# Final combine and output RMS norm split between the tensor engine and the vector engine, with the expert loop's last gathers trimmed

A Trainium2 kernel in raw Bass, reviewed for correctness before it was run.

## The reference

~~~python
import jax, jax.numpy as jnp
from jax import lax
import numpy as np
D_MODEL = 1024
BATCH = 1
SEQ = 512
DEPTH = 1
DEC_BATCH = 8
DEC_SEQ = 8
PAST_LEN = 4096
PAGE_SIZE = 128
D_MIX = D_MODEL
D_A = D_MIX // 2
D_B = D_MIX - D_A
GROUP_DIM = 64
N_GROUPS_A = D_A // GROUP_DIM
N_GROUPS_B = D_B // GROUP_DIM
CONV_A = 3
CONV_B = 31
IN_COLS = 3 * D_A + 2 * D_B
N_EXPERT_GROUPS = 4
EXPERTS_PER_GROUP = 8
N_EXPERTS = N_EXPERT_GROUPS * EXPERTS_PER_GROUP
TOP_K_FINE = 2
D_EXPERT = D_MODEL // 4
RMS_EPS = 1e-6
LN_EPS = 1e-5
kernel_name = "hymba_conv_hier_moe_step"
def _rmsnorm(x, g):
    xf = x.astype(jnp.float32)
    y = xf * lax.rsqrt(jnp.mean(xf * xf, axis=-1, keepdims=True) + RMS_EPS)
    return (y * g.astype(jnp.float32)).astype(x.dtype)
def _layernorm(x, g, b):
    xf = x.astype(jnp.float32)
    mu = jnp.mean(xf, axis=-1, keepdims=True)
    var = jnp.mean(jnp.square(xf - mu), axis=-1, keepdims=True)
    y = (xf - mu) * lax.rsqrt(var + LN_EPS)
    return (y * g.astype(jnp.float32) + b.astype(jnp.float32)).astype(x.dtype)
def _causal_dwconv(u_pad, w):
    c = u_pad.shape[-1]
    return lax.conv_general_dilated(
        u_pad, w[:, None, :].astype(u_pad.dtype), window_strides=(1,), padding='VALID',
        dimension_numbers=('NWC', 'WIO', 'NWC'), feature_group_count=c)
def _hier_moe(h, w_coarse, b_coarse, w_fine, b_fine, w_gate, w_up, w_down):
    n, t_len, d = h.shape
    t = h.reshape(n * t_len, d)
    coarse_logits = (t @ w_coarse).astype(jnp.float32) + b_coarse.astype(jnp.float32)
    coarse_prob = jax.nn.softmax(coarse_logits, axis=-1)
    grp = jnp.argmax(coarse_logits, axis=-1)
    p_grp = jnp.take_along_axis(coarse_prob, grp[:, None], axis=-1)
    fine_logits = jnp.einsum('td,gde->tge', t, w_fine).astype(jnp.float32) + b_fine.astype(jnp.float32)
    fine_sel = jnp.take_along_axis(fine_logits, grp[:, None, None], axis=1)[:, 0]
    top_v, top_i = lax.top_k(fine_sel, TOP_K_FINE)
    p_exp = jax.nn.softmax(top_v, axis=-1) * p_grp
    expert_idx = grp[:, None] * EXPERTS_PER_GROUP + top_i
    combine = jnp.sum(jax.nn.one_hot(expert_idx, N_EXPERTS, dtype=jnp.float32) * p_exp[..., None], axis=1)
    out = jnp.zeros((n * t_len, d), jnp.float32)
    for e in range(N_EXPERTS):
        hid = jax.nn.silu(t @ w_gate[e]) * (t @ w_up[e])
        out = out + combine[:, e:e + 1] * (hid @ w_down[e]).astype(jnp.float32)
    return out.astype(h.dtype).reshape(n, t_len, d)
def _layer(x, prev_a, prev_b, g_mix, w_in, conv_a_w, conv_b_w, conv_b_bias, ln_g, ln_b, w_out,
           g_ffn, w_coarse, b_coarse, w_fine, b_fine, w_gate, w_up, w_down):
    h = _rmsnorm(x, g_mix)
    proj = h @ w_in
    b_a = proj[..., :D_A]
    c_a = proj[..., D_A:2 * D_A]
    v_a = proj[..., 2 * D_A:3 * D_A]
    v_b = proj[..., 3 * D_A:3 * D_A + D_B]
    g_b = proj[..., 3 * D_A + D_B:]
    u_pad = jnp.concatenate([prev_a.astype(x.dtype), c_a * v_a], axis=1)
    z_a = b_a * _causal_dwconv(u_pad, conv_a_w)
    new_a = u_pad[:, -(CONV_A - 1):]
    g_pad = jnp.concatenate([prev_b.astype(x.dtype), v_b * jax.nn.sigmoid(g_b)], axis=1)
    z_b = _causal_dwconv(g_pad, conv_b_w) + conv_b_bias
    z_b = jax.nn.silu(_layernorm(z_b, ln_g, ln_b))
    new_b = g_pad[:, -(CONV_B - 1):]
    x = x + jnp.concatenate([z_a, z_b], axis=-1) @ w_out
    x = x + _hier_moe(_rmsnorm(x, g_ffn), w_coarse, b_coarse, w_fine, b_fine, w_gate, w_up, w_down)
    return x, new_a, new_b
def setup_inputs(seed: int = 0) -> dict:
    key = jax.random.key(seed)
    ks = jax.random.split(key, 24)
    f32 = jnp.float32
    nrm = lambda k, shape, s: jax.random.normal(k, shape, f32) * s
    return {
        "x_prompt": nrm(ks[0], (BATCH, SEQ, D_MODEL), 1.0),
        "x_sample": nrm(ks[1], (DEC_BATCH, DEC_SEQ, D_MODEL), 1.0),
        "state_conv_a": nrm(ks[2], (DEPTH, DEC_BATCH, CONV_A - 1, D_A), 1.0),
        "state_conv_b": nrm(ks[3], (DEPTH, DEC_BATCH, CONV_B - 1, D_B), 1.0),
        "g_mix": 1.0 + nrm(ks[4], (DEPTH, D_MODEL), 0.02),
        "w_in": nrm(ks[5], (DEPTH, D_MODEL, IN_COLS), D_MODEL ** -0.5),
        "conv_a_w": nrm(ks[6], (DEPTH, CONV_A, D_A), CONV_A ** -0.5),
        "conv_b_w": nrm(ks[7], (DEPTH, CONV_B, D_B), CONV_B ** -0.5),
        "conv_b_bias": nrm(ks[8], (DEPTH, D_B), 0.02),
        "ln_g": 1.0 + nrm(ks[9], (DEPTH, D_B), 0.02),
        "ln_b": nrm(ks[10], (DEPTH, D_B), 0.02),
        "w_out": nrm(ks[11], (DEPTH, D_MIX, D_MODEL), D_MIX ** -0.5),
        "g_ffn": 1.0 + nrm(ks[12], (DEPTH, D_MODEL), 0.02),
        "w_coarse": nrm(ks[13], (DEPTH, D_MODEL, N_EXPERT_GROUPS), D_MODEL ** -0.5),
        "b_coarse": nrm(ks[14], (DEPTH, N_EXPERT_GROUPS), 0.01),
        "w_fine": nrm(ks[15], (DEPTH, N_EXPERT_GROUPS, D_MODEL, EXPERTS_PER_GROUP), D_MODEL ** -0.5),
        "b_fine": nrm(ks[16], (DEPTH, N_EXPERT_GROUPS, EXPERTS_PER_GROUP), 0.01),
        "w_gate": nrm(ks[17], (DEPTH, N_EXPERTS, D_MODEL, D_EXPERT), D_MODEL ** -0.5),
        "w_up": nrm(ks[18], (DEPTH, N_EXPERTS, D_MODEL, D_EXPERT), D_MODEL ** -0.5),
        "w_down": nrm(ks[19], (DEPTH, N_EXPERTS, D_EXPERT, D_MODEL), D_EXPERT ** -0.5),
        "g_final": 1.0 + nrm(ks[20], (D_MODEL,), 0.02),
    }
def reference(x_prompt, x_sample, state_conv_a, state_conv_b, g_mix, w_in, conv_a_w, conv_b_w,
              conv_b_bias, ln_g, ln_b, w_out, g_ffn, w_coarse, b_coarse, w_fine, b_fine,
              w_gate, w_up, w_down, g_final):
    xp, xs = x_prompt, x_sample
    na_p, nb_p, na_s, nb_s = [], [], [], []
    for l in range(DEPTH):
        params = (g_mix[l], w_in[l], conv_a_w[l], conv_b_w[l], conv_b_bias[l], ln_g[l], ln_b[l],
                  w_out[l], g_ffn[l], w_coarse[l], b_coarse[l], w_fine[l], b_fine[l],
                  w_gate[l], w_up[l], w_down[l])
        zero_a = jnp.zeros((xp.shape[0], CONV_A - 1, D_A), xp.dtype)
        zero_b = jnp.zeros((xp.shape[0], CONV_B - 1, D_B), xp.dtype)
        xp, a_p, b_p = _layer(xp, zero_a, zero_b, *params)
        xs, a_s, b_s = _layer(xs, state_conv_a[l], state_conv_b[l], *params)
        na_p.append(a_p); nb_p.append(b_p); na_s.append(a_s); nb_s.append(b_s)
    y_prompt = _rmsnorm(xp, g_final)
    y_sample = _rmsnorm(xs, g_final)
    new_conv_a_prompt = jnp.stack(na_p, axis=0)
    new_conv_b_prompt = jnp.stack(nb_p, axis=0)
    new_conv_a_sample = jnp.stack(na_s, axis=0)
    new_conv_b_sample = jnp.stack(nb_s, axis=0)
    return (y_prompt, y_sample, new_conv_a_prompt, new_conv_b_prompt, new_conv_a_sample, new_conv_b_sample)
_drawn_inputs = setup_inputs
def setup_inputs(seed=0):
    import zlib
    import numpy as np
    out = dict(_drawn_inputs(seed))
    spreads = {}
    factors = {'conv_b_bias': 3.144,
     'ln_g': 8.981,
     'ln_b': 3.759,
     'b_coarse': 11.549,
     'b_fine': 13.663,
     'g_final': 25.722,
     'g_ffn': 3.09}
    for name, (base, spread) in spreads.items():
        noise = np.random.default_rng([zlib.crc32(name.encode()), seed]).standard_normal(out[name].shape)
        drawn = base * np.exp(spread * noise) if base else spread * noise
        out[name] = __import__('jax').numpy.asarray(drawn.astype(out[name].dtype))
    for name, factor in factors.items():
        out[name] = (out[name] * factor).astype(out[name].dtype)
    return out
~~~

## The kernel before

This version passed the check below.

Parts that the change does not touch are left out, as marked.

~~~python
import concourse.bass as bass
from concourse import mybir
from contextlib import ExitStack
D = 1024
P = 128
KC = D // P
SEQ = 512
NS, SL = 8, 8
NTOK = SEQ + NS * SL
NT = (NTOK + P - 1) // P
TROWS = [min(P, NTOK - t * P) for t in range(NT)]
CUT = [slice(0, 2 * P), slice(2 * P, NTOK)]
LEN = [2 * P, NTOK - 2 * P]
DA = 512
CC = DA // P
KA, KB = 3, 31
HA, HB = KA - 1, KB - 1
UA = HA + SEQ + NS * (HA + SL)
UB = HB + SEQ + NS * (HB + SL)
SA, SB = HA + SEQ, HB + SEQ
WA, WB = HA + SL, HB + SL
NG, EG = 4, 8
NE = NG * EG
F = 256
T = 64
NSLOT = 6
WR = 2 * NG + NE
NEVER = -3.0e38
NPAIR = NE // 2
NBLK = NPAIR + NE + (2 * NTOK - NE * (T // 2 + 1)) // T
NIDX = NBLK + 4
PAD = 2048
QR = NS * HB // 2
XN_DVE = 4
RMS_EPS, LN_EPS = 1e-6, 1e-5
def build_step(nc, a, out):
    fp32, bf16, fp16 = mybir.dt.float32, mybir.dt.bfloat16, mybir.dt.float16
    i32, u32 = mybir.dt.int32, mybir.dt.uint32
    ALU = mybir.AluOpType
    ACT = mybir.ActivationFunctionType
    AX = mybir.AxisListType
    y_prompt, y_sample, na_p, nb_p, na_s, nb_s = out
    ctx = ExitStack()
    with ctx:
        def sb(name, shape, dt=fp32):
            return ctx.enter_context(nc.sbuf_tensor(name, shape, dt))
        def sem(name):
            return ctx.enter_context(nc.semaphore(name))
        h2_dram = nc.dram_tensor("h2_rows", (NTOK, D), fp32, kind="Internal").ap()
        y_dram = nc.dram_tensor("y_rows", (2 * NTOK, D), fp32, kind="Internal").ap()
        y_half = y_dram.rearrange("r (h d) -> (r h) d", h=2)
        PART = KC * F
        RX = sb("region_x", [P, NT * D])
        RH = sb("region_h", [P, NT * D])
        RW = sb("region_w", [P, 5 * KC * DA])
        SLOT0 = sb("slot0", [P, 3 * PART])
# ... lines 57 to 60 left out
        hT = RH[:, 0:KC * NTOK].rearrange("p (k n) -> p k n", k=KC)
        x1 = RH[:, :].rearrange("p (t d) -> p t d", t=NT)
        SEC = KC * DA
        sec = {n: RW[:, i * SEC:(i + 1) * SEC].rearrange("p (k n) -> p k n", k=KC)
               for i, n in enumerate(["vb", "gb", "c", "va", "b"])}
        w_out_sb = RW[:, 0:2 * SEC].rearrange("p (k n) -> p k n", k=KC)
        places = [(SLOT0, 0, SLOT0, 2 * PART),
# ... lines 68 to 86 left out
        gffn = ub_t[:, 0:D]
        gfin = ub_t[:, 0:D]
        stage = [RX[0:T, 0:D], RX[T:P, 0:D]]
        xT = z_t[:, 2 * PART:2 * PART + KC * T].rearrange("p (k n) -> p k n", k=KC)
        yblk = [ua_t[:, 3 * P + b * D // 2:3 * P + (b + 1) * D // 2] for b in range(2)]
        sg_m = ua_t[:, 0:P]
        hid = ua_t[:, P:2 * P]
        hidT = ua_t[:, 2 * P:3 * P]
        yg = [[(SLOT0 if k == 0 else RW)[:, t * D:(t + 1) * D] for t in range(NT)] for k in range(2)]
        ident = sb("ident", [P, P])
        lnmean = sb("lnmean", [P, P])
        before = sb("before", [P, P], bf16)
        onesb = sb("onesb", [P, P], bf16)
        pst = sb("pst", [P, DA])
        prow = pst[0:KB + KA + 3, :]
        grow = sb("grow", [2 * KC, P])
        par = sb("par", [P, CC * (KB + KA + 3)])
        gains = sb("gains", [P, 2 * KC])
        gmix, gffn_k = gains[:, 0:KC], gains[:, KC:2 * KC]
        sa_rows = sb("sa_rows", [NS * HA, DA])
        sb_rows = sb("sb_rows", [P, 2 * DA])
        st_b = sb_rows
        xrow = sb_rows[0:T, :]
        st_p = pst
        hist_b = sb("hist_b", [P, CC * NS * HB])[:, :].rearrange("p (c n) -> p c n", c=CC)
        hist_a = sb("hist_a", [P, CC * NS * HA])[:, :].rearrange("p (c n) -> p c n", c=CC)
        wr = sb("wr", [P, KC * WR])
        rbias = sb("rbias", [P, WR])
        small = sb("small", [P, 64])
        lg = sb("lg", [P, NT * WR])
        RTW = 900
        rt = sb("rt", [P, RTW])
        rti = sb("rti", [P, 160], i32)
        rtu = sb("rtu", [P, 32 + 8 * NT], u32)
        maskb = sb("maskb", [P, NT * NE], bf16)
        gidx = sb("gidx", [T, NIDX], u32)
        sidx = sb("sidx", [P, NIDX], u32)
        gcol = sb("gcol", [T, 2], u32)
        scol = sb("scol", [P, 2], u32)
        bound = sb("bound", [1, NE + 4], i32)
        PAIRS, ODD, LASTP = NE + 1, NE + 2, NE + 3
        eps_rms, eps_ln = small[:, 60:61], small[:, 61:62]
        carry = sb("carry", [P, 4])[:, :]
        NCON = 22 + 2 * CC
        NP = KB + KA + 3
        parv = par[:, :].rearrange("p (c n) -> p c n", c=CC)
# ... lines 133 to 136 left out
        ps = [ctx.enter_context(nc.psum_tensor(f"bank{i}", [P, 512], fp32)) for i in range(8)]
# ... lines 138 to 150 left out
        s_sq1 = sem("s_sq1")
        s_rms1, s_rms2, s_rms3, s_lnsd = sem("s_rms1"), sem("s_rms2"), sem("s_rms3"), sem("s_lnsd")
        s_xn = sem("s_xn")
        s_xT = sem("s_xT")
# ... lines 155 to 198 left out
        s_tab = sem("s_tab")
        s_route = sem("s_route")
        s_gi = sem("s_gi")
        s_si = sem("s_si")
        s_stage = sem("s_stage")
        s_gath = [sem(f"s_gath{b}") for b in range(2)]
        s_xt_ps = sem("s_xt_ps")
        s_xt = sem("s_xt")
        s_gu = sem("s_gu")
        s_silu = sem("s_silu")
        s_hid = sem("s_hid")
        s_hT_ps = sem("s_hT_ps")
        s_hidT = sem("s_hidT")
        s_down = sem("s_down")
        s_yc = sem("s_yc")
        s_ysc = [sem(f"s_ysc{b}") for b in range(2)]
        s_mv = sem("s_mv")
        s_wexp = [[sem(f"s_wexp{i}_{n}") for n in ("gate", "up", "down")] for i in range(NSLOT)]
        s_yg = [[sem(f"s_yg{k}_{t}") for t in range(NT)] for k in range(2)]
        s_sq3 = sem("s_sq3")
        s_fin1, s_fin = sem("s_fin1"), sem("s_fin")
        s_rstd3, s_scaled = sem("s_rstd3"), sem("s_scaled")
        s_norm = [sem(f"s_norm{t}") for t in range(NT)]
        s_out = sem("s_out")
        at = [0]
        def col(n):
            at[0] += n
            return rt[:, at[0] - n:at[0]]
        iota32, iotaq, rplace = col(NE), col(NBLK), col(P)
        iota16, groupof = col(NPAIR), col(NE)
        row_f = col(2 * NT)
        halfp = col(1)
        pgr, ngm, w12 = col(NT), col(NT), col(2 * NT)
        sbase = col(NE)
        pfx = [col(16 + NE), col(16 + NE)]
        pick2 = col(4 * NE)
        v8 = col(8 * NT)
        e4, barred, masked, dlt = col(NG * NT), col(NE), col(NE), col(NT)
        mark = col(2)
        low32, sgn, sgnq, lower = col(2 * NT), col(2 * NT), col(2 * NT), col(2 * NT)
        rankf, rplf = col(2 * NT), col(2 * NT)
        blkf = col(2 * NT)
        assert at[0] <= RTW
# ... lines 242 to 270 left out
        def _(sp):
# ... lines 272 to 274 left out
            def load_x(t):
                sp.dma_start(x_in[0:TROWS[t], t, :], rows_of(t)).then_inc(s_x[t], 16)
            cols = {"b": 0, "c": 1, "va": 2, "vb": 3, "gb": 4}
            w_in = a["w_in"][0].rearrange("(k p) n -> p k n", p=P)
            def load_vb(lo, hi, done):
                sp.dma_start(sec["vb"][:, lo:hi, :], w_in[:, lo:hi, cols["vb"] * DA:(cols["vb"] + 1) * DA]).then_inc(done, 16)
            for t in range(2):
                load_x(t)
# ... lines 283 to 321 left out
            for t in range(NT):
                sp.dma_start(x1[0:TROWS[t], t, :], rows_of(t)).then_inc(s_xr, 16)
            sp.wait_ge(s_cb, 1)
            load_part(0, 2, 0)
# ... lines 326 to 358 left out
            odd = sp.value_load(bound[0:1, ODD:ODD + 1], min_val=0, max_val=1)
            sp.wait_ge(s_ysc[1], pairs * 16)
            sp.wait_ge(s_ysc[0], (pairs + odd) * 16)
            for t in range(NT):
                for k in range(2):
                    sp.dma_start(yg[k][t][0:TROWS[t], :], y_dram[k * NTOK + t * P:k * NTOK + t * P + TROWS[t], :])\
                      .then_inc(s_yg[k][t], 16)
            for t in range(NT):
                dst = y_prompt[0, t * P:(t + 1) * P, :] if t < NT - 1 else y_sample.rearrange("s l d -> (s l) d")
                sp.wait_ge(s_norm[t], 1)
                sp.dma_start(dst, x1[0:TROWS[t], t, :]).then_inc(s_out, 16)
            sp.wait_ge(s_hout, 16 * 5)
            sp.wait_ge(s_out, 16 * NT)
        @block.scalar
        def _(act):
            def rms(at, n, t, squared, done):
                act.wait_ge(squared, t + 1)
                nc.scalar.activation(small[0:n, at + 24 + t:at + 25 + t], small[0:n, at + t:at + t + 1], ACT.Sqrt,
                                     scale=1.0 / D, bias=eps_rms[0:n, :]).then_inc(done, 1)
            for i, name in enumerate(("g_mix", "g_ffn")):
                act.dma_start(grow[i * KC:(i + 1) * KC, :], a[name][0].rearrange("(k p) -> k p", p=P)).then_inc(s_gmix, 16)
# ... lines 380 to 382 left out
            for t in range(NT):
# ... lines 384 to 387 left out
                nc.scalar.activation(sqj[0:n, :], x_in[0:n, t, :], ACT.Square,
                                     accum_out=small[0:n, t:t + 1]).then_inc(s_sq1, 1)
                rms(0, n, t, s_sq1, s_rms1)
            for t in range(XN_DVE, NT):
# ... lines 392 to 419 left out
            for c in range(CC):
# ... lines 421 to 424 left out
                if c == 1:
                    act.wait_ge(s_hist, 3)
                    nc.scalar.activation(st_p[0:HB, :], ps[6][0:HB, :], ACT.Copy)
                    nc.scalar.activation(st_b[0:QR, 0:DA], ps[7][0:QR, :], ACT.Copy).then_inc(s_histc, 1)
                if c == 3:
                    act.wait_ge(s_var, 1)
                    for j in range(2):
                        nc.scalar.activation(rs[:, CUT[j]], ps[6 + j][:, 0:LEN[j]], ACT.Sqrt, bias=eps_ln).then_inc(s_lnsd, 1)
                if c:
                    act.wait_ge(s_za, c)
                evac(2 * CC + 3 * c + 2, 2, st[4], ACT.Copy)
                if c == 1:
                    act.wait_ge(s_hist, 4)
                    nc.scalar.activation(st_b[0:QR, DA:2 * DA], ps[6][0:QR, :], ACT.Copy).then_inc(s_histc, 1)
                if c == 2:
                    for k in range(CC):
                        act.wait_ge(s_dev, k + 1)
                        nc.scalar.activation(sq[:, k, :], z[:, CC + k, :], ACT.Square).then_inc(s_sqb, 1)
            for j in range(2):
                for k in range(CC):
                    act.wait_ge(s_zn, j * CC + k + 1)
                    nc.scalar.activation(z[:, CC + k, CUT[j]], z[:, CC + k, CUT[j]], ACT.Silu,
                                         scale=parv[:, k, KB + KA + 1:KB + KA + 2],
                                         bias=parv[:, k, KB + KA + 2:KB + KA + 3]).then_inc(s_zb, 1)
            act.wait_ge(s_var, 1)
            act.dma_start(gffn, a["g_ffn"].to_broadcast([P, D])).then_inc(s_gf, 16)
            for t in range(NT):
                n = TROWS[t]
                act.wait_ge(s_x1, 2 * t + 2)
                if t >= 2:
                    act.wait_ge(s_h2d[t % 2], 16 * (t // 2))
                nc.scalar.activation(h2[0:n, t % 2, :], x1[0:n, t, :], ACT.Square,
                                     accum_out=small[0:n, 8 + t:9 + t]).then_inc(s_sq2, 1)
                rms(8, n, t, s_sq2, s_rms2)
                if t:
                    act.wait_ge(s_lg, t)
                for j in range(2):
                    act.wait_ge(s_x1t, 2 * t + j + 1)
                    nc.scalar.activation(x1T[:, 4 * j:4 * j + 4, 0:n],
                                         ps[4 + j][:, 0:4 * n].rearrange("p (k n) -> p k n", k=4), ACT.Copy)\
                      .then_inc(s_x1T, 1)
                act.wait_ge(s_h2, t + 1)
                act.dma_start(h2_dram[t * P:t * P + n, :], h2[0:n, t % 2, :]).then_inc(s_h2d[t % 2], 16)
            act.wait_ge(s_histc, 4)
            act.dma_start(gfin, a["g_final"].rearrange("(l d) -> l d", l=1).to_broadcast([P, D])).then_inc(s_gfin, 16)
            act.dma_start(nb_p[0, 0], st_p[0:HB, :]).then_inc(s_hout, 16)
            act.dma_start(na_s[0].rearrange("s j c -> (s j) c"), st_p[32:32 + NS * HA, :]).then_inc(s_hout, 16)
# ... lines 472 to 478 left out
            act.wait_ge(s_tab, 1)
            pairs = act.value_load(bound[0:1, PAIRS:PAIRS + 1], min_val=NPAIR // 2, max_val=NBLK // 2)
            odd = act.value_load(bound[0:1, ODD:ODD + 1], min_val=0, max_val=1)
            def tokens_out(n):
                act.wait_ge(s_xt_ps, n)
                nc.scalar.activation(xT[:, :, :].rearrange("p k n -> p (k n)"), ps[0][:, :], ACT.Copy).then_inc(s_xt, 1)
            def block_of(q, b):
                act.wait_ge(s_gu, q * 2 + (b + 1))
                nc.scalar.activation(sg_m, ps[1][:, 0:P], ACT.Silu).then_inc(s_silu, 1)
                tokens_out(q * 2 + (b + 2))
                act.wait_ge(s_down, q * 2 + (b + 1))
                if not isinstance(q, int):
                    act.wait_ge(s_ysc[b], q * 16)
                nc.scalar.activation(yblk[b], ps[3][:, :], ACT.Copy).then_inc(s_yc, 1)
            tokens_out(1)
            for b in range(2):
                block_of(0, b)
            with act.Fori(1, pairs) as q:
                for b in range(2):
                    block_of(q, b)
            with act.If(odd > 0):
                block_of(pairs, 0)
            nc.scalar.activation(small[:, 62:63], eps_rms, ACT.Sqrt)
            for t in range(NT):
                n = TROWS[t]
                act.wait_ge(s_fin, t + 1)
                nc.scalar.activation(yg[0][t][0:n, :], x1[0:n, t, :], ACT.Square,
                                     accum_out=small[0:n, 16 + t:17 + t]).then_inc(s_sq3, 1)
                rms(16, n, t, s_sq3, s_rms3)
                if t < NT - 1:
                    act.wait_ge(s_rstd3, t + 1)
                    nc.scalar.activation(x1[0:n, t, :], x1[0:n, t, :], ACT.Copy,
                                         scale=small[0:n, 40 + t:41 + t]).then_inc(s_scaled, 1)
        @block.gpsimd
        def _(pool):
            pool.memset(eps_rms, RMS_EPS).then_inc(s_eps, 1)
            pool.memset(ident[:, :], 0.0).then_inc(s_const0, 1)
            pool.memset(before[:, :], 1.0).then_inc(s_const0, 1)
            pool.memset(lnmean[:, :], 1.0 / DA).then_inc(s_const, 1)
            pool.memset(onesb[:, :], 1.0).then_inc(s_const, 1)
            for c in range(CC):
                pool.memset(ub[:, c, 0:HB], 0.0).then_inc(s_const, 1)
                pool.memset(ua[:, c, 0:HA], 0.0).then_inc(s_const, 1)
            pool.memset(lg[:, :], 0.0).then_inc(s_const, 1)
            pool.memset(rbias[:, NG:2 * NG], NEVER).then_inc(s_const, 1)
            pool.memset(wrv[:, :, NG:2 * NG], 0.0).then_inc(s_const, 1)
            pool.memset(carry, 0.0).then_inc(s_const, 1)
            pool.memset(nbi[:, 0:16], 0).then_inc(s_const, 1)
            for v in pfx:
                pool.memset(v[:, 0:16], 0.0).then_inc(s_const, 1)
            pool.memset(bound[0:1, 0:1], 0).then_inc(s_const, 1)
            pool.memset(gidx[:, NBLK:NIDX], PAD).then_inc(s_const, 1)
            pool.memset(eps_ln, LN_EPS).then_inc(s_const, 1)
            H = T // 4
            halves = rplace.rearrange("p (k h a b) -> p k h a b", k=2, h=2, a=H)
            rows_lower, rows_upper = halves[:, :, 0, :, :], halves[:, :, 1, :, :]
            for v, pat, base, mul in ((iota32, [[1, NE]], 0, 0), (iotaq, [[1, NBLK]], 1, 0),
# ... lines 536 to 540 left out
                pool.iota(v, pattern=pat, base=base, channel_multiplier=mul,
                          allow_small_or_imprecise_dtypes=True).then_inc(s_const, 1)
            pool.wait_ge(s_const0, 2)
            pool.affine_select(out=ident[:, :], in_=ident[:, :], compare_op=ALU.not_equal, fill=1.0,
                               base=0, pattern=[[-1, P]], channel_multiplier=1).then_inc(s_const, 1)
            pool.affine_select(out=before[:, :], in_=before[:, :], compare_op=ALU.is_gt, fill=0.0,
# ... lines 547 to 562 left out
            for c in range(CC):
# ... lines 564 to 572 left out
                if c:
                    pool.wait_ge(s_za, c)
                pool.tensor_scalar(tA[:, 0:n3], ua[:, c, 0:n3], wA(c, 0), None, ALU.mult).then_inc(s_pa, 1)
                pool.tensor_scalar(tB[:, 0:n3], ua[:, c, 1:1 + n3], wA(c, 1), None, ALU.mult).then_inc(s_pa, 1)
                pool.wait_ge(s_pa, base + 2)
                pool.tensor_tensor(tA[:, 0:n3], tA[:, 0:n3], tB[:, 0:n3], ALU.add).then_inc(s_pa, 1)
                pool.wait_ge(s_pa, base + 3)
                pool.tensor_scalar(tB[:, 0:n3], ua[:, c, 2:2 + n3], wA(c, 2), None, ALU.mult).then_inc(s_pa, 1)
                pool.wait_ge(s_pa, base + 4)
                pool.tensor_tensor(tA[:, 0:n3], tA[:, 0:n3], tB[:, 0:n3], ALU.add).then_inc(s_pa, 1)
# ... lines 583 to 597 left out
            def fetch(b, rows):
                pool.indirect_dma_start(stage[b], None, h2_dram[:, :],
                                        bass.IndirectOffsetOnAxis(ap=rows, axis=0),
                                        bounds_check=NTOK - 1, oob_is_err=False).then_inc(s_gath[b], 16)
            for b in range(2):
                fetch(b, gidx[:, b:b + 1])
            pairs = pool.value_load(bound[0:1, PAIRS:PAIRS + 1], min_val=NPAIR // 2, max_val=NBLK // 2)
            odd = pool.value_load(bound[0:1, ODD:ODD + 1], min_val=0, max_val=1)
            def gather(g, b):
                pool.tensor_copy(gcol[:, b:b + 1], gidx[:, bass.ds(g, 1)]).then_inc(s_gi, 1)
                pool.wait_ge(s_gi, g - 1)
                pool.tensor_tensor(carry[:, 0:1], carry[:, 1:2], carry[:, 1:2], ALU.add)
                fetch(b, gcol[:, b:b + 1])
            def scatter(g, b):
                pool.wait_ge(s_yc, g + 2)
                pool.tensor_copy(scol[:, b:b + 1], sidx[:, bass.ds(g, 1)]).then_inc(s_si, 1)
                pool.wait_ge(s_si, g + 1)
                pool.tensor_tensor(carry[:, 2:3], carry[:, 1:2], carry[:, 1:2], ALU.add)
                pool.indirect_dma_start(y_half, bass.IndirectOffsetOnAxis(ap=scol[:, b:b + 1], axis=0),
                                        yblk[b], None,
                                        bounds_check=4 * NTOK - 1, oob_is_err=False).then_inc(s_ysc[b], 16)
            for g in range(2, 4):
                pool.wait_ge(s_mv, g - 1)
                gather(g, g % 2)
            with pool.Fori(0, pairs) as h:
                for b in range(2):
                    pool.wait_ge(s_mv, h * 2 + (b + 3))
                    gather(h * 2 + (b + 4), b)
                    scatter(h * 2 + b, b)
            with pool.If(odd > 0):
                scatter(pairs * 2, 0)
            for t in range(NT - 1):
                pool.wait_ge(s_scaled, t + 1)
                pool.tensor_tensor(x1[:, t, :], x1[:, t, :], gfin, ALU.mult).then_inc(s_norm[t], 1)
        @block.vector
        def _(dve):
            done = [0]
            def link(ins):
                done[0] += 1
                ins.then_inc(s_dve, 1)
                dve.wait_ge(s_dve, done[0])
            dve.wait_ge(s_const, NCON)
            nc.vector.tensor_copy(row_f, rowi)
            link(nc.vector.tensor_scalar(nblki, parti, T.bit_length() - 1, None, ALU.arith_shift_right))
            link(nc.vector.tensor_copy(halfp, nblki))
            def rstd(at, n, t):
                c = small[0:n, at + 24 + t:at + 25 + t]
                link(nc.vector.reciprocal(c, c))
            def gain_in(t):
                n = TROWS[t]
                dve.wait_ge(s_xT, t + 1)
                for j in range(2):
                    ins = nc.vector.tensor_tensor(hT[:, 4 * j:4 * j + 4, t * P:t * P + n],
                                                  ps[4 + 2 * (t % 2) + j][:, 0:4 * n].rearrange("p (k n) -> p k n", k=4),
                                                  gmix[:, 4 * j:4 * j + 4].unsqueeze(2).to_broadcast([P, 4, n]), ALU.mult)
                ins.then_inc(s_hT, 1)
            def norm_in(t):
                n = TROWS[t]
                dve.wait_ge(s_rms1, t + 1)
                if t >= XN_DVE:
                    c = small[0:n, 24 + t:25 + t]
                    nc.vector.reciprocal(c, c).then_inc(s_rstd1, 1)
                    return
                rstd(0, n, t)
                if t >= 2:
                    dve.wait_ge(s_xT, t - 1)
                nc.vector.tensor_scalar(xn[0:n, t % 2, :], x_in[0:n, t, :], small[0:n, 24 + t:25 + t], None,
                                        ALU.mult).then_inc(s_xn, 1)
            norm_in(0)
# ... lines 667 to 713 left out
            def add_chunks(v, ready):
# ... lines 715 to 718 left out
                return nc.vector.tensor_tensor(sq[:, 0, :], sq[:, 0, :], sq[:, 2, :], ALU.add)
            add_chunks(lambda k: z[:, CC + k, :], lambda k: None).then_inc(s_cb, 1)
            dve.wait_ge(s_mu, 1)
            for k in range(CC):
# ... lines 723 to 825 left out
            for i, sh in enumerate((1, 2, 4, 8, 16)):
                src, dst = sums[i], sums[i + 1]
                if i == 0:
                    nc.vector.scalar_tensor_tensor(out=dst[:, 16:16 + NE], in0=src[:, 16:16 + NE], scalar=1.0,
                                                   in1=src[:, 15:15 + NE], op0=ALU.add, op1=ALU.add)
                    ins = shifted(NT - 2, 2)
                else:
                    ins = nc.vector.tensor_tensor(dst[:, 16:16 + NE], src[:, 16:16 + NE], src[:, 16 - sh:16 - sh + NE], ALU.add)
                if i == 1:
# ... lines 835 to 849 left out
            for t in (NT - 2, NT - 1):
                place_rows(nc.vector, t).then_inc(s_placel, 1)
            nc.vector.tensor_scalar(bound[0:1, PAIRS:PAIRS + 1], nblki[0:1, :], 1, None, ALU.arith_shift_right)
            nc.vector.tensor_scalar(bound[0:1, ODD:ODD + 1], nblki[0:1, :], 1, None, ALU.bitwise_and)
            link(nc.vector.tensor_scalar(pairi[0:1, :], nblki[0:1, :], 1, None, ALU.arith_shift_right))
            nc.vector.tensor_scalar(bound[0:1, LASTP:LASTP + 1], pairi[0:1, :], -1, None, ALU.add)
            dve.wait_ge(s_inv, 1)
            nc.vector.tensor_scalar(vge[0:T, :], ps[0][0:T, 0:NBLK], float(PAD - NTOK), -float(NTOK), ALU.is_le, ALU.mult)
# ... lines 858 to 861 left out
            nc.vector.memset(mark[:, 1:2], 1.0).then_inc(s_tab, 1)
            dve.wait_ge(s_ex, 2)
            link(nc.vector.tensor_reduce(pgr, e4.rearrange("p (t g) -> p t g", g=NG), AX.X, ALU.add))
            link(nc.vector.tensor_scalar(ngm, dlt, 1.0, None, ALU.add))
            link(nc.vector.tensor_tensor(pgr, pgr, ngm, ALU.mult))
            link(nc.vector.reciprocal(w12[:, 0:NT], pgr))
            link(nc.vector.tensor_tensor(w12[:, NT:2 * NT], w12[:, 0:NT], dlt, ALU.mult))
            dve.wait_ge(s_tab, 1)
            pairs = dve.value_load(bound[0:1, PAIRS:PAIRS + 1], min_val=NPAIR // 2, max_val=NBLK // 2)
            odd = dve.value_load(bound[0:1, ODD:ODD + 1], min_val=0, max_val=1)
            def move(q, b):
                dve.wait_ge(s_gath[b], q * 16 + 16)
                if not isinstance(q, int) or b:
                    dve.wait_ge(s_xt_ps, q * 2 + b)
                nc.vector.tensor_copy(xrow.rearrange("r (k p) -> r k p", k=KC),
                                      stage[b].rearrange("r (p k) -> r k p", k=KC)).then_inc(s_mv, 1)
            def block_of(q, b):
                dve.wait_ge(s_silu, q * 2 + (b + 1))
                nc.vector.tensor_tensor(hid, sg_m, ps[1][:, P:2 * P], ALU.mult).then_inc(s_hid, 1)
                dve.wait_ge(s_hT_ps, q * 2 + (b + 1))
                nc.vector.tensor_copy(hidT, ps[2][:, 0:P]).then_inc(s_hidT, 1)
                move(q + 1, b)
            dve.wait_ge(s_hout, 16 * 5)
            move(0, 0)
            move(0, 1)
            with nc.vector.Fori(0, pairs) as q:
                for b in range(2):
                    block_of(q, b)
            with nc.vector.If(odd > 0):
                block_of(pairs, 0)
            dve.wait_ge(s_gfin, 16)
            def rstd_out(t):
                c = small[0:TROWS[t], 40 + t:41 + t]
                dve.wait_ge(s_rms3, t + 1)
                nc.vector.reciprocal(c, c).then_inc(s_rstd3, 1)
            for t in range(NT):
                n = TROWS[t]
                xt = x1[0:n, t, :]
                for k in range(2):
                    dve.wait_ge(s_yg[k][t], 16)
                    ins = nc.vector.scalar_tensor_tensor(out=xt, in0=yg[k][t][0:n, :],
                                                         scalar=w12[0:n, k * NT + t:k * NT + t + 1],
                                                         in1=xt, op0=ALU.mult, op1=ALU.add)
                    if k == 0:
                        ins.then_inc(s_fin1, 1)
                        if t:
                            rstd_out(t - 1)
                        dve.wait_ge(s_fin1, t + 1)
                ins.then_inc(s_fin, 1)
            rstd_out(NT - 1)
            dve.wait_ge(s_rstd3, NT)
            nc.vector.scalar_tensor_tensor(out=xt, in0=xt, scalar=small[0:n, 40 + t:41 + t], in1=gfin[0:n, :],
                                           op0=ALU.mult, op1=ALU.mult).then_inc(s_norm[t], 1)
        @block.tensor
        def _(pe):
            mm = nc.tensor.matmul
            tr = nc.tensor.transpose
            pe.wait_ge(s_const, NCON)
            def keep_busy(n, bank=5):
                for _ in range(n):
                    mm(ps[bank][:, :], onesb[:, :], ident[:, :].bitcast(bf16)[:, 0:2 * P].unsqueeze(1)
                       .to_broadcast([P, 2, 2 * P]), start=True, stop=True)
            keep_busy(8, 3)
            pe.wait_ge(s_gmix, 32)
            tr(ps[0][:, 0:2 * KC], grow[:, :], ident[0:2 * KC, 0:2 * KC]).then_inc(s_gT, 1)
            def params():
                pe.wait_ge(s_par, 16 * 8)
                for c in range(CC):
                    for i in range(2):
                        at = (c % 2) * NS * HB + i * QR
                        tr(ps[2 + c // 2][:, at:at + QR], sb_rows[0:QR, i * DA + c * P:i * DA + (c + 1) * P], ident[0:QR, 0:QR])
                pe.wait_ge(s_hT, NT - 1)
                for c in range(CC):
                    cs = slice(c * P, (c + 1) * P)
                    tr(ps[6][:, c * NP:(c + 1) * NP], prow[:, cs], ident[0:NP, 0:NP])
                    ins = tr(ps[6][:, 256 + c * NS * HA:256 + (c + 1) * NS * HA], sa_rows[:, cs], ident[0:NS * HA, 0:NS * HA])
                ins.then_inc(s_pT, 1)
            def x_transpose(t):
                n = TROWS[t]
                pe.wait_ge(s_xn, t + 1)
                if t >= 2:
                    pe.wait_ge(s_hT, t - 1)
                for k in range(KC):
                    ins = tr(ps[4 + 2 * (t % 2) + k // 4][:, (k % 4) * n:(k % 4 + 1) * n], xn[0:n, t % 2, k * P:(k + 1) * P],
                             ident[0:n, 0:n])
                ins.then_inc(s_xT, 1)
            def half_chunk(name, c, bank, j, ks):
                for k in ks:
                    ins = mm(ps[2 * bank + j][:, 0:LEN[j]], sec[name][:, k, c * P:(c + 1) * P],
                             hT[:, k, CUT[j]], start=(k == 0), stop=(k == KC - 1))
                return ins
            def chunk(name, c, bank):
                for k in range(KC):
                    for j in range(2):
                        ins = mm(ps[2 * bank + j][:, 0:LEN[j]], sec[name][:, k, c * P:(c + 1) * P],
                                 hT[:, k, CUT[j]], start=(k == 0), stop=(k == KC - 1))
                ins.then_inc(s_chunk, 1)
# ... lines 959 to 962 left out
            half_chunk("vb", 0, 0, 0, range(KC // 2))
            keep_busy(2, 3)
            for t in range(2, NT):
                x_transpose(t)
# ... lines 967 to 1104 left out
            H = T // 2
# ... lines 1106 to 1109 left out
            def block_of(g, halves, turn):
                pe.wait_ge(s_xt, g + 1)
                for k in range(KC):
                    for h in range(2):
                        if halves[0] == halves[1]:
                            ins = mm(ps[1][h * T:(h + 1) * T, 0:2 * P].rearrange("p (w f) -> p w f", w=2), xT[:, k, :],
                                     wgu[halves[0]][:, :, k, h, :], start=(k == 0), stop=(k == KC - 1))
                            continue
                        for half, i in enumerate(halves):
                            r0 = h * T + half * H
                            ins = mm(ps[1][r0:r0 + H, 0:2 * P].rearrange("p (w f) -> p w f", w=2),
                                     xT[:, k, half * H:(half + 1) * H],
                                     wgu[i][:, :, k, h, :], start=(k == 0), stop=(k == KC - 1))
                ins.then_inc(s_gu, 1)
                pe.wait_ge(s_mv, g + 2)
                mm(ps[5][0:32, 0:1], onesb[:, 0:32], onesb[:, 0:1], start=True, stop=True)
                tokens(0, KC // 2)
                pe.wait_ge(s_hid, g + 1)
                tr(ps[2][:, 0:P], hid, ident[:, :]).then_inc(s_hT_ps, 1)
                tokens(KC // 2, KC).then_inc(s_xt_ps, 1)
                pe.wait_ge(s_hidT, g + 1)
# ... lines 1131 to 1133 left out
                for c in range(F // P):
                    for quarter in range(4):
                        r0, h = quarter % 2 * H, quarter // 2
                        ins = mm(ps[3][quarter * H:(quarter + 1) * H, :], hidT[:, c * T + r0:c * T + r0 + H],
                                 wdn[halves[quarter % 2]][:, c, h * 512:(h + 1) * 512],
                                 start=(c == 0), stop=(c == F // P - 1))
                ins.then_inc(s_down, 1)
            keep_busy(18)
            pe.wait_ge(s_tab, 1)
            pe.wait_ge(s_mv, 1)
            tokens(0, KC).then_inc(s_xt_ps, 1)
            def pair(it, i):
                e = it * NSLOT + i
                first = pe.value_load(bound[0:1, bass.ds(e, 1)], min_val=0, max_val=NBLK - 1)
                after = pe.value_load(bound[0:1, bass.ds(e + 1, 1)], min_val=1, max_val=NBLK)
                end = pe.value_load(bound[0:1, bass.ds(e + 2, 1)], min_val=1, max_val=NBLK)
                for part in range(2):
                    pe.wait_ge(s_wexp[i][part], it * 16 + 16)
                with pe.If(after > first + 1):
                    with pe.Fori(first, after - 1) as g:
                        block_of(g, (i, i), it)
                for part in range(2):
                    pe.wait_ge(s_wexp[i + 1][part], it * 16 + 16)
                block_of(after - 1, (i, i + 1), it)
                with pe.If(end > after):
                    with pe.Fori(after, end) as g:
                        block_of(g, (i + 1, i + 1), it)
            with pe.Fori(0, NE // NSLOT) as it:
                for i in range(0, NSLOT, 2):
                    pair(it, i)
            for i in range(0, NE % NSLOT, 2):
                pair(NE // NSLOT, i)
_INS = ["x_prompt", "x_sample", "state_conv_a", "state_conv_b", "g_mix", "w_in", "conv_a_w", "conv_b_w",
        "conv_b_bias", "ln_g", "ln_b", "w_out", "g_ffn", "w_coarse", "b_coarse", "w_fine", "b_fine",
        "w_gate", "w_up", "w_down", "g_final"]
_OUTS = [(1, SEQ, D), (NS, SL, D), (1, 1, HA, DA), (1, 1, HB, DA), (1, NS, HA, DA), (1, NS, HB, DA)]
def kernel(**inputs):
    import numpy as _np
    import concourse.bacc as _bacc
    from concourse import mybir as _mybir
    from concourse.bass_utils import run_bass_kernel_spmd as _run
    nc = _bacc.Bacc("TRN2", target_bir_lowering=False, num_devices=1)
    arrays, args, outs = {}, {}, []
    for name in _INS:
        v = _np.ascontiguousarray(inputs[name])
        arrays[f"in_{name}"] = v
        args[name] = nc.dram_tensor(f"in_{name}", v.shape, _mybir.dt.from_np(v.dtype), kind="ExternalInput").ap()
    for i, shape in enumerate(_OUTS):
        outs.append(nc.dram_tensor(f"out_{i}", shape, _mybir.dt.float32, kind="ExternalOutput").ap())
    build_step(nc, args, outs)
    r = _run(nc, [arrays], core_ids=[0])
    return tuple(r.results[0][f"out_{i}"] for i in range(len(_OUTS)))
~~~

## The change

The change shortens the kernel's tail. Token tiles 1 and 3 are combined on the tensor engine, which accumulates `x1` through the identity and the two expert rows through diagonal weight matrices in PSUM banks 4 to 7, while the vector engine combines tiles 0, 2 and 4. ScalarE squares the PSUM halves, GpSimd folds one half-sum and epsilon into a bias, and VectorE applies the reciprocal root and `gfin` in one operation per piece. Filler matmuls keep the array busy until the expert rows arrive, and the gathers and the odd-block move whose results nobody used are dropped.

~~~diff
--- before.py
+++ after.py
@@ -31,8 +31,9 @@
 NIDX = NBLK + 4
 PAD = 2048
 QR = NS * HB // 2
 XN_DVE = 4
+BY_PE = (1, 3)
 RMS_EPS, LN_EPS = 1e-6, 1e-5
 def build_step(nc, a, out):
     fp32, bf16, fp16 = mybir.dt.float32, mybir.dt.bfloat16, mybir.dt.float16
     i32, u32 = mybir.dt.int32, mybir.dt.uint32
@@ -107,8 +108,9 @@
         sb_rows = sb("sb_rows", [P, 2 * DA])
         st_b = sb_rows
         xrow = sb_rows[0:T, :]
         st_p = pst
+        diag = [[pst[:, (2 * i + k) * P:(2 * i + k + 1) * P] for k in range(2)] for i in range(len(BY_PE))]
         hist_b = sb("hist_b", [P, CC * NS * HB])[:, :].rearrange("p (c n) -> p c n", c=CC)
         hist_a = sb("hist_a", [P, CC * NS * HA])[:, :].rearrange("p (c n) -> p c n", c=CC)
         wr = sb("wr", [P, KC * WR])
         rbias = sb("rbias", [P, WR])
@@ -216,9 +218,10 @@
         s_wexp = [[sem(f"s_wexp{i}_{n}") for n in ("gate", "up", "down")] for i in range(NSLOT)]
         s_yg = [[sem(f"s_yg{k}_{t}") for t in range(NT)] for k in range(2)]
         s_sq3 = sem("s_sq3")
         s_fin1, s_fin = sem("s_fin1"), sem("s_fin")
-        s_rstd3, s_scaled = sem("s_rstd3"), sem("s_scaled")
+        s_rstd3, s_diag, s_comb = sem("s_rstd3"), sem("s_diag"), sem("s_comb")
+        s_sqhalf, s_eps3 = sem("s_sqhalf"), sem("s_eps3")
         s_norm = [sem(f"s_norm{t}") for t in range(NT)]
         s_out = sem("s_out")
         at = [0]
         def col(n):
@@ -500,16 +503,24 @@
                 block_of(pairs, 0)
             nc.scalar.activation(small[:, 62:63], eps_rms, ACT.Sqrt)
             for t in range(NT):
                 n = TROWS[t]
-                act.wait_ge(s_fin, t + 1)
+                if t in BY_PE:
+                    i = BY_PE.index(t)
+                    act.wait_ge(s_comb, i + 1)
+                    nc.scalar.activation(yg[0][t][:, 512:D], ps[5 + 2 * i][:, :], ACT.Square,
+                                         accum_out=small[:, 8 + t:9 + t]).then_inc(s_sqhalf, 1)
+                    nc.scalar.activation(yg[0][t][:, 0:512], ps[4 + 2 * i][:, :], ACT.Square,
+                                         accum_out=small[:, 16 + t:17 + t]).then_inc(s_sq3, 1)
+                    act.wait_ge(s_sq3, t + 1)
+                    act.wait_ge(s_eps3, i + 1)
+                    nc.scalar.activation(small[:, 40 + t:41 + t], small[:, 16 + t:17 + t], ACT.Sqrt,
+                                         scale=1.0 / D, bias=small[:, 48 + t:49 + t]).then_inc(s_rms3, 1)
+                    continue
+                act.wait_ge(s_fin, t - sum(p < t for p in BY_PE) + 1)
                 nc.scalar.activation(yg[0][t][0:n, :], x1[0:n, t, :], ACT.Square,
                                      accum_out=small[0:n, 16 + t:17 + t]).then_inc(s_sq3, 1)
                 rms(16, n, t, s_sq3, s_rms3)
-                if t < NT - 1:
-                    act.wait_ge(s_rstd3, t + 1)
-                    nc.scalar.activation(x1[0:n, t, :], x1[0:n, t, :], ACT.Copy,
-                                         scale=small[0:n, 40 + t:41 + t]).then_inc(s_scaled, 1)
         @block.gpsimd
         def _(pool):
             pool.memset(eps_rms, RMS_EPS).then_inc(s_eps, 1)
             pool.memset(ident[:, :], 0.0).then_inc(s_const0, 1)
@@ -618,18 +629,21 @@
                                         bounds_check=4 * NTOK - 1, oob_is_err=False).then_inc(s_ysc[b], 16)
             for g in range(2, 4):
                 pool.wait_ge(s_mv, g - 1)
                 gather(g, g % 2)
-            with pool.Fori(0, pairs) as h:
+            with pool.Fori(0, pairs - 1) as h:
                 for b in range(2):
                     pool.wait_ge(s_mv, h * 2 + (b + 3))
                     gather(h * 2 + (b + 4), b)
                     scatter(h * 2 + b, b)
+            for b in range(2):
+                scatter(pairs * 2 + (b - 2), b)
             with pool.If(odd > 0):
                 scatter(pairs * 2, 0)
-            for t in range(NT - 1):
-                pool.wait_ge(s_scaled, t + 1)
-                pool.tensor_tensor(x1[:, t, :], x1[:, t, :], gfin, ALU.mult).then_inc(s_norm[t], 1)
+            for i, t in enumerate(BY_PE):
+                pool.wait_ge(s_sqhalf, i + 1)
+                pool.tensor_scalar(small[:, 48 + t:49 + t], small[:, 8 + t:9 + t], 1.0 / D, RMS_EPS, ALU.mult, ALU.add)\
+                    .then_inc(s_eps3, 1)
         @block.vector
         def _(dve):
             done = [0]
             def link(ins):
@@ -879,40 +893,55 @@
                 dve.wait_ge(s_silu, q * 2 + (b + 1))
                 nc.vector.tensor_tensor(hid, sg_m, ps[1][:, P:2 * P], ALU.mult).then_inc(s_hid, 1)
                 dve.wait_ge(s_hT_ps, q * 2 + (b + 1))
                 nc.vector.tensor_copy(hidT, ps[2][:, 0:P]).then_inc(s_hidT, 1)
-                move(q + 1, b)
             dve.wait_ge(s_hout, 16 * 5)
+            for i, t in enumerate(BY_PE):
+                for k in range(2):
+                    nc.vector.tensor_scalar(diag[i][k], ident[:, :], w12[:, k * NT + t:k * NT + t + 1], None,
+                                            ALU.mult).then_inc(s_diag, 1)
             move(0, 0)
             move(0, 1)
             with nc.vector.Fori(0, pairs) as q:
                 for b in range(2):
                     block_of(q, b)
+                    move(q + 1, b)
             with nc.vector.If(odd > 0):
                 block_of(pairs, 0)
             dve.wait_ge(s_gfin, 16)
-            def rstd_out(t):
-                c = small[0:TROWS[t], 40 + t:41 + t]
+            def add_rows(t, done):
+                n = TROWS[t]
+                for k in range(2):
+                    dve.wait_ge(s_yg[k][t], 16)
+                    if k:
+                        dve.wait_ge(s_fin1, done)
+                    nc.vector.scalar_tensor_tensor(out=x1[0:n, t, :], in0=yg[k][t][0:n, :],
+                                                   scalar=w12[0:n, k * NT + t:k * NT + t + 1],
+                                                   in1=x1[0:n, t, :], op0=ALU.mult, op1=ALU.add)\
+                        .then_inc(s_fin if k else s_fin1, 1)
+            def normed(t):
+                n = TROWS[t]
+                c = small[0:n, 40 + t:41 + t]
                 dve.wait_ge(s_rms3, t + 1)
                 nc.vector.reciprocal(c, c).then_inc(s_rstd3, 1)
-            for t in range(NT):
-                n = TROWS[t]
-                xt = x1[0:n, t, :]
-                for k in range(2):
-                    dve.wait_ge(s_yg[k][t], 16)
-                    ins = nc.vector.scalar_tensor_tensor(out=xt, in0=yg[k][t][0:n, :],
-                                                         scalar=w12[0:n, k * NT + t:k * NT + t + 1],
-                                                         in1=xt, op0=ALU.mult, op1=ALU.add)
-                    if k == 0:
-                        ins.then_inc(s_fin1, 1)
-                        if t:
-                            rstd_out(t - 1)
-                        dve.wait_ge(s_fin1, t + 1)
-                ins.then_inc(s_fin, 1)
-            rstd_out(NT - 1)
-            dve.wait_ge(s_rstd3, NT)
-            nc.vector.scalar_tensor_tensor(out=xt, in0=xt, scalar=small[0:n, 40 + t:41 + t], in1=gfin[0:n, :],
-                                           op0=ALU.mult, op1=ALU.mult).then_inc(s_norm[t], 1)
+                dve.wait_ge(s_rstd3, t + 1)
+                if t in BY_PE:
+                    i = BY_PE.index(t)
+                    for j in range(2):
+                        ins = nc.vector.scalar_tensor_tensor(out=x1[:, t, j * 512:(j + 1) * 512], in0=ps[4 + 2 * i + j][:, :],
+                                                             scalar=c, in1=gfin[:, j * 512:(j + 1) * 512],
+                                                             op0=ALU.mult, op1=ALU.mult)
+                else:
+                    ins = nc.vector.scalar_tensor_tensor(out=x1[0:n, t, :], in0=x1[0:n, t, :], scalar=c, in1=gfin[0:n, :],
+                                                         op0=ALU.mult, op1=ALU.mult)
+                ins.then_inc(s_norm[t], 1)
+            add_rows(0, 1)
+            normed(0)
+            add_rows(2, 2)
+            normed(1)
+            add_rows(4, 3)
+            for t in (2, 3, 4):
+                normed(t)
         @block.tensor
         def _(pe):
             mm = nc.tensor.matmul
             tr = nc.tensor.transpose
@@ -1162,8 +1191,20 @@
                 for i in range(0, NSLOT, 2):
                     pair(it, i)
             for i in range(0, NE % NSLOT, 2):
                 pair(NE // NSLOT, i)
+            pe.wait_ge(s_diag, 2 * len(BY_PE))
+            for i, t in enumerate(BY_PE):
+                for j in range(2):
+                    mm(ps[4 + 2 * i + j][:, :], ident[:, :], x1[:, t, j * 512:(j + 1) * 512], start=True, stop=False)
+            keep_busy(18, 0)
+            for i, t in enumerate(BY_PE):
+                for k in range(2):
+                    pe.wait_ge(s_yg[k][t], 16)
+                    for j in range(2):
+                        ins = mm(ps[4 + 2 * i + j][:, :], diag[i][k], yg[k][t][:, j * 512:(j + 1) * 512],
+                                 start=False, stop=(k == 1))
+                ins.then_inc(s_comb, 1)
 _INS = ["x_prompt", "x_sample", "state_conv_a", "state_conv_b", "g_mix", "w_in", "conv_a_w", "conv_b_w",
         "conv_b_bias", "ln_g", "ln_b", "w_out", "g_ffn", "w_coarse", "b_coarse", "w_fine", "b_fine",
         "w_gate", "w_up", "w_down", "g_final"]
 _OUTS = [(1, SEQ, D), (NS, SL, D), (1, 1, HA, DA), (1, 1, HB, DA), (1, NS, HA, DA), (1, NS, HB, DA)]
~~~

## The check

The check is the build for the chip, then a run in the instruction-level simulator with its race detector on. The run must end, and the outputs must be finite and agree with the reference within bounds. The ways it can end:

A. it passes
B. a data race: two accesses to the same memory (SBUF, PSUM or DRAM) that nothing orders, a PSUM bank conflict among them
C. a semaphore race: a wait that different increments can meet, or an increment or clear that is not ordered with a wait and can change what the wait sees
D. deadlock or hang: instructions wait on each other for ever, whether the build finds the cycle, the simulator stops, or the run times out
E. NaN or inf turns up in an output or on the way
F. wrong values: finite, but they differ from the reference by more than the check allows
G. a read of memory that was never written or still holds another tile's data, or an access out of bounds
H. the build refuses the kernel: no space, an operand or instruction that the hardware rules do not allow, or a check of the builder such as low-precision accumulation
I. the chip stops the program with an error

## The review, before the run

**Expert loop, counts.** Let G = 2·pairs + odd.
- Gathers now cover blocks 0 to 2·pairs+1, so each `s_gath[b]` ends at 16·(pairs+1). The last `move(pairs, b)` waits for exactly that.
- `s_mv` ends at 2·pairs+2. The odd block has g = 2·pairs and its `pe.wait_ge(s_mv, g + 2)` needs 2·pairs+2, so dropping its move is safe.
- `move(pairs, 1)` needs `s_xt_ps` ≥ 2·pairs+1, which the initial transpose plus 2·pairs blocks supply.
- The two peeled scatters are blocks 2·pairs-2 and 2·pairs-1. `s_si` stays consecutive and `s_ysc` still ends at pairs and pairs+odd, as SP expects.
- `pairs` is at least 8, so `pairs - 1` and `b - 2` never produce a negative trip count or index.

**Diagonals.** `diag` reuses `pst`. It is written after `dve.wait_ge(s_hout, 16 * 5)`, when all history outputs have left. `w12` is linked. Four increments meet `pe.wait_ge(s_diag, 2 * len(BY_PE))`.

**Banks 4 to 7.** Each holds one group: `start=True` with `x1`, then four diagonal matmuls per tile across its two banks. The block loop touches only bank 5 of these, from PE. ACT reads after `s_comb`. VectorE reads after `s_rms3`, which follows both ACT reads. No two engines meet in a bank here.

**Tail semaphores.**
- `s_fin` waits are 1, 2, 3 for tiles 0, 2, 4 and match `add_rows`.
- `s_sq3`, `s_rms3` and `s_rstd3` count t+1.
- `s_sqhalf` → Pool → `s_eps3` → ACT has no cycle. `add_rows(2)` precedes `normed(1)`, so ACT's tile 2 is not blocked.
- `s_norm[t]` fires once per tile.

**Junk and layout.** The squares of tiles 1 and 3 overwrite `yg[0][t]` only after `s_comb`. Tiles 1 and 3 have 128 full rows, so no unwritten row enters the contraction as 0·NaN. `x1` is overwritten only after PE has read it.

**Numerics.** Half-sum/D + eps is the bias and the other half-sum is scaled by 1/D, which gives the right mean square. All operands are fp32.

**Least trusted: `keep_busy(18, 0)`.** It writes all of bank 0. In every block, including the last, PE runs `tokens(KC // 2, KC).then_inc(s_xt_ps, 1)` into `ps[0]`. ACT answers with `tokens_out(q * 2 + (b + 2))`, an ACT copy that reads the whole of `ps[0]` and increments `s_xt`.

During the loop the next block's `pe.wait_ge(s_xt, g + 1)` protects that read. After the last block, g = G-1, ACT still performs `tokens_out(G + 1)` and raises `s_xt` to G+1. PE's last visible wait on `s_xt` was for G.

PE's waits after that final transpose are these:
- `s_hidT` ≥ G descends from VectorE and from ACT's `silu`, which ACT issues before `tokens_out`.
- `s_diag` was met before the loop.
- The `s_yg` waits would order it, because they descend from `s_yc`, but they come after `keep_busy`.

The three omitted lines of `block_of` probably wait for down weights and perhaps for an earlier `s_yc`. A wait for block G-2's copy would not cover this read either.

So ACT's last read of bank 0 and PE's filler write have no visible ordering. By time, the down matmuls and four `x1` matmuls probably put the read first, but no semaphore says so. The Trainium skill's PSUM page says that hardware does not arbitrate a TensorE write against a ScalarE read in the same bank and quadrant, and asks for a semaphore. Bank 1 or 2 would have been safe, since their last readers precede `s_hidT`. A wait on `s_xt` ≥ G+1 would also close it. The old version had no PE write after the last block, so the unneeded final `tokens_out` was harmless.

The remaining doubt is whether an omitted line orders that read.

A 31%, B 58%, C 2%, D 3%, E 1%, F 2%, G 1%, H 2%, I 0%.

Forecast: B

## The result

The version failed with a data race.

~~~text
PsumBankConflict: PSUM bank conflict (core 0): PE WRITE(bank0) and the earlier Activation READ(bank0) both use PSUM bank 0, partitions 0-31, and nothing orders them: the earlier instruction is Activation instruction #205 and engine PE is only synchronized with Activation instructions through #204. Two engines may not access one 2048-byte PSUM bank within the same 32-partition quadrant at the same time, reads included and whether or not their bytes overlap (here partitions 0-127 on Activation and 0-127 on PE): the bank is one single-ported RAM per partition and the hardware does not arbitrate. On trn2 the NEFF runs to completion and NRT reports TRAINIUM_NC_ERROR_TYPE_PSUM_COLLISION (NRT_EXEC_COMPLETED_WITH_ERR, code 1004), a colliding read can return corrupted data and a colliding Activation or DVE write is mostly dropped; measured for every pairing of a PE write, an Activation read or write and a DVE read or write in one block, clean across quadrants and across banks. Order the two with a semaphore wait, or put them on different banks. (neuron-cc's scheduler fences such pairs, in a pass concourse does not run; Tile serializes the accesses to each PSUM bank.)
Prior Instruction I-625 : ACT Activation wait:S[s_xt_ps]>=R[Activation_tmp_622] out=[dt.float32@z_set+4096:[[4608, 128], [1, 512]]] in=[dt.float32@bank0_set:[[512, 128], [1, 512]], 0, 1, 0] func=ActivationFunctionType.Copy  update:S[s_xt]++1
Current Instruction I-3354 :  PE Matmult out=[dt.float32@bank0_set:[[512, 128], [1, 512]]] in=[dt.bfloat16@ident_set:[[256, 128], [0, 2], [1, 256]], dt.bfloat16@onesb_set:[[128, 128], [1, 128]]] start_tensor_calc=True stop_tensor_calc=True tile_size=(128, 128) tile_position=(0, 0) 
~~~

## The repair

A later version passed the same check. Against the failing version:

~~~diff
--- before.py
+++ after.py
@@ -613,38 +613,39 @@
             for b in range(2):
                 fetch(b, gidx[:, b:b + 1])
             pairs = pool.value_load(bound[0:1, PAIRS:PAIRS + 1], min_val=NPAIR // 2, max_val=NBLK // 2)
             odd = pool.value_load(bound[0:1, ODD:ODD + 1], min_val=0, max_val=1)
             def gather(g, b):
                 pool.tensor_copy(gcol[:, b:b + 1], gidx[:, bass.ds(g, 1)]).then_inc(s_gi, 1)
                 pool.wait_ge(s_gi, g - 1)
                 pool.tensor_tensor(carry[:, 0:1], carry[:, 1:2], carry[:, 1:2], ALU.add)
                 fetch(b, gcol[:, b:b + 1])
-            def scatter(g, b):
-                pool.wait_ge(s_yc, g + 2)
+            def scatter(g, b, count):
+                pool.wait_ge(s_yc, count)
                 pool.tensor_copy(scol[:, b:b + 1], sidx[:, bass.ds(g, 1)]).then_inc(s_si, 1)
-                pool.wait_ge(s_si, g + 1)
+                pool.wait_ge(s_si, count)
                 pool.tensor_tensor(carry[:, 2:3], carry[:, 1:2], carry[:, 1:2], ALU.add)
                 pool.indirect_dma_start(y_half, bass.IndirectOffsetOnAxis(ap=scol[:, b:b + 1], axis=0),
                                         yblk[b], None,
                                         bounds_check=4 * NTOK - 1, oob_is_err=False).then_inc(s_ysc[b], 16)
+            pool.memset(scol[:, :], 0).then_inc(s_si, 1)
             for g in range(2, 4):
                 pool.wait_ge(s_mv, g - 1)
                 gather(g, g % 2)
             with pool.Fori(0, pairs - 1) as h:
                 for b in range(2):
                     pool.wait_ge(s_mv, h * 2 + (b + 3))
                     gather(h * 2 + (b + 4), b)
-                    scatter(h * 2 + b, b)
+                    scatter(h * 2 + b, b, h * 2 + (b + 2))
             for b in range(2):
-                scatter(pairs * 2 + (b - 2), b)
+                scatter(pairs * 2 + (b - 2), b, pairs * 2 + b)
             with pool.If(odd > 0):
-                scatter(pairs * 2, 0)
+                scatter(pairs * 2, 0, pairs * 2 + 2)
             for i, t in enumerate(BY_PE):
                 pool.wait_ge(s_sqhalf, i + 1)
                 pool.tensor_scalar(small[:, 48 + t:49 + t], small[:, 8 + t:9 + t], 1.0 / D, RMS_EPS, ALU.mult, ALU.add)\
                     .then_inc(s_eps3, 1)
         @block.vector
         def _(dve):
             done = [0]
             def link(ins):
                 done[0] += 1
@@ -1190,19 +1191,19 @@
             with pe.Fori(0, NE // NSLOT) as it:
                 for i in range(0, NSLOT, 2):
                     pair(it, i)
             for i in range(0, NE % NSLOT, 2):
                 pair(NE // NSLOT, i)
             pe.wait_ge(s_diag, 2 * len(BY_PE))
             for i, t in enumerate(BY_PE):
                 for j in range(2):
                     mm(ps[4 + 2 * i + j][:, :], ident[:, :], x1[:, t, j * 512:(j + 1) * 512], start=True, stop=False)
-            keep_busy(18, 0)
+            keep_busy(18, 1)
             for i, t in enumerate(BY_PE):
                 for k in range(2):
                     pe.wait_ge(s_yg[k][t], 16)
                     for j in range(2):
                         ins = mm(ps[4 + 2 * i + j][:, :], diag[i][k], yg[k][t][:, j * 512:(j + 1) * 512],
                                  start=False, stop=(k == 1))
                 ins.then_inc(s_comb, 1)
 _INS = ["x_prompt", "x_sample", "state_conv_a", "state_conv_b", "g_mix", "w_in", "conv_a_w", "conv_b_w",
         "conv_b_bias", "ln_g", "ln_b", "w_out", "g_ffn", "w_coarse", "b_coarse", "w_fine", "b_fine",
~~~

## Which parts matter

Each of these was run through the same check:

- only the part of the repair at lines 630 to 630 (from `for g in range(2, 4):`) of the failing version: failed with a data race ("RaceCondition: Single-core race (core 0) / READ(scol) without proper synchronization with prior op WRITE(scol) which is Pool instruction #111, but this READ is only synchronized with Pool instructions through #108. / Prior Instruction I-886 :  PL TensorCopy out=[dt.uint32@scol_set:[[2, 128], [1, 1]]] in=[dt.uint32@sidx_set:R[Pool_tmp_889][[53, 128], [1, 1]]]  update:S[s_si]++1")
- the repair without its part at lines 630 to 630 (from `for g in range(2, 4):`) of the failing version: deadlocked ("DeadlockException: Deadlock detected! / simulate(): machine quiescent with 20 timeline(s) still parked — deadlock: /   core 0 I-1672: parked on SemWait { wait: SyncWait { sync_type: semaphore, id: 185, ant_name: Some("s_silu"), wait_mode: sem_ge_reg, wait_value: None, wait_reg: Some("DVE_tmp_1669") }, receive_overhead_ns: 7 }")
- the repair without its part at lines 1199 to 1199 (from `keep_busy(18, 0)`) of the failing version: failed with a data race, as before

## Why

**The fault.** The change adds a filler write into PSUM bank 0 after the expert loop:

`keep_busy(18, 0)`

`keep_busy` writes `ps[bank][:, :]`, so all 128 partitions of the bank. The last other user of bank 0 is ScalarE. PE ends its work on bank 0 in each block with `tokens(KC // 2, KC).then_inc(s_xt_ps, 1)`, and ScalarE answers from `tokens_out` by copying the whole of `ps[0]` into `xT` and raising `s_xt`.

Let G be the number of blocks. The opening `tokens_out(1)` plus one copy per block raise `s_xt` to G+1. PE waits with `pe.wait_ge(s_xt, g + 1)` at the top of block g, so its last such wait, at g = G-1, is for G. No later block waits for the last copy. Before the change PE did not write bank 0 again, so the missing wait cost nothing.

PE's later waits do not help:
- `s_hid` and `s_hidT` descend from ScalarE's Silu. In ScalarE's `block_of` the Silu stands directly before `tokens_out`.
- `s_diag` is raised by VectorE before its block loop.
- The `s_yg` waits would order the read, but they stand after the filler.

The message fits. The earlier access is a ScalarE Copy of bank 0 that waits on `s_xt_ps` and raises `s_xt`. Its wait value is a register, so it is neither `tokens_out(1)` nor a copy of `block_of(0, b)`. PE is ordered with ScalarE through #204 and the read is #205, which fits a Silu followed at once by the copy. The PE instruction reads `ident` as bf16 and `onesb` and writes bank 0, which is the filler.

**The repair.** `keep_busy(18, 1)` removes the fault. The last readers of bank 1 are the Silu on `ps[1][:, 0:P]` and VectorE's product on `ps[1][:, P:2 * P]`. Both precede `s_hid`, which PE waits for in that block. This cures the conflict: the unordered pair no longer shares a bank. With the rest of the repair but without this line, the run fails with the same race.

**What is unrelated.** The `scatter` edits only renumber `s_si`. The new `pool.memset(scol[:, :], 0).then_inc(s_si, 1)` adds one increment, and each `count` works out to g+2:
- loop: `h * 2 + (b + 2)` for g = 2h+b;
- peeled: `pairs * 2 + b` for g = 2·pairs+b-2;
- odd block: `pairs * 2 + 2` for g = 2·pairs.

The `s_yc` wait is g+2 as before. The `s_si` wait rises by one with its extra increment.

The two halves need each other:
- With the memset alone, `pool.wait_ge(s_si, g + 1)` is met by the memset and the g earlier copies, without block g's own copy. The read of `scol` then races with its write, which is the reported race.
- Without the memset, the first scatter's copy raises `s_si` to 1 and Pool's next wait needs 2. The next increment is a later copy on Pool, behind that wait. Pool therefore holds itself, its scatters and gathers stop, and a VectorE wait on `s_silu` is among those left parked.

Neither failure is the original one.

**Not settled.** The bank line alone was not run. By the counts it should suffice, since the failing version's `s_si` and `s_yc` waits were already consistent. A wait on `s_xt` for G+1 before the filler should also order the pair; not run.

## On a chip

If the two accesses met in time, yes: the Trainium skill's PSUM page says a TensorE write and a ScalarE read in one bank and quadrant raise `PSUM_COLLISION`, the run ends with status 1004, and the colliding read mostly returns wrong data. By the code the spoiled copy would fill an `xT` that no later block reads, so the error status is the likelier harm. Nothing shown says that they meet: the down-projection matmuls and four matmuls on `x1` stand between the last transposes and the filler.

## The review in hindsight

The review was right in letter and cause. The deciding step was to count `s_xt` past the last trip: "After the last block, g = G-1, ACT still performs `tokens_out(G + 1)` and raises `s_xt` to G+1. PE's last visible wait on `s_xt` was for G."

It then closed the indirect routes one at a time. It noted that `s_hidT` descends from a Silu "which ACT issues before `tokens_out`". That is the gap between #204 and #205 in the message. It also saw that the `s_yg` waits come after the filler.

It named bank 1 as a safe target, and the later version used that bank. Its other suggestions, bank 2 and a wait for G+1, are not run.

It left open whether the three omitted lines of `block_of` held a covering wait, and said so. The run shows that no ordering covered the read. No real flaw stands out in the reasoning.

## What to carry to other kernels

When a change adds a write to a PSUM bank after a loop, find every other engine's last access to that bank, reads included, and count its semaphore past the final trip. A software-pipelined loop can end with one extra read whose ordering wait lives in a next trip that never comes. Filler matmuls count as writes: check that a wait the engine has already made covers the completion of every other engine's last access to their bank, and that nothing in the bank is still needed. When a semaphore gains a starting increment, recount every wait on it in the same change; the runs with one half but not the other gave a race and a deadlock.
